# A change to a kernel

A Trainium2 kernel in raw Bass. Each change is traced through the code before it is run; then its result is given, and at the end why.

## The inputs

From the reference program:

~~~python
D_MODEL = 1024
BATCH = 1
SEQ = 256
DEPTH = 2
HEAD_DIM = 64
N_HEADS_DIFF = 4
N_HEADS_FOX = 4
N_HEADS_SB = 4
N_HEADS_DSA = 4
N_IDX_HEADS = 8
IDX_DIM = 64
TOPK_MAX = 256
ROPE_THETA = 500000.0
ROPE_DIM = HEAD_DIM // 4
Q_BLOCK = 128
D_FF = 2816
N_BRANCH = 4
NORM_EPS = 1e-6
SUBLN_EPS = 1e-5
W_DIFF = N_HEADS_DIFF * 2 * HEAD_DIM
W_FOX = N_HEADS_FOX * HEAD_DIM
W_SB = N_HEADS_SB * HEAD_DIM
W_DSA = N_HEADS_DSA * HEAD_DIM
IN_SPLITS = (
    W_DIFF, W_DIFF, W_DIFF,
    W_FOX, W_FOX, W_FOX, N_HEADS_FOX,
    W_SB, W_SB, W_SB,
    W_DSA, W_DSA, W_DSA, N_IDX_HEADS * IDX_DIM, IDX_DIM, N_IDX_HEADS,
)
IN_WIDTH = sum(IN_SPLITS)
DEPTH_2 = 1
CTX_LEN = 256
GRID_W = 64
H_A = 4
DK_A = 128
DV_A = 128
C_A = H_A * DV_A
SHORT_CONV = 5
CHUNK = 64
H_B = 8
N_B = 64
C_B = H_B * N_B
LORA_W = 64
LORA_A = 64
LORA_G = 128
A_COLS = 4 * C_A + 4 * H_A
B_COLS = 3 * C_B + 2 * LORA_W + 2 * LORA_A + LORA_G
IN_COLS = A_COLS + B_COLS + 2 * D_MODEL
N_GROUPS = 4
TOP_K = 2
def setup_inputs(seed=0):
    out = dict(first_inputs(seed))
    for name, value in second_inputs(seed + 1).items():
        if name != "x":
            out[name + "_2"] = value
    return out
def setup_inputs(seed=0):
    import zlib
    import numpy as np
    out = dict(_drawn_inputs(seed))
    spreads = {}
    factors = {'ffn1_norm': 3.379,
     'mix_norm': 2.924,
     'lam_q2': 7.79,
     'lam_k2': 3.192,
     'diff_gain': 5.582,
     'b_gate': 8.0,
     'ffn2_norm': 4.225,
     'ada_b_2': 5.162,
     'norm_mix_g_2': 3.646,
     'gdn_a_log_2': 3.123,
     'gdn_onorm_g_2': 7.61,
     'rwkv_w2_2': 6.528,
     'rwkv_a0_2': 8.0,
     'rwkv_k_k_2': 35.024,
     'rwkv_k_a_2': 4.048,
     'rwkv_lnx_g_2': 64.0,
     'rwkv_lnx_b_2': 64.0,
     'router_grp_b_2': 200.0,
     'router_exp_b_2': 56.832,
     'c_ctx_2': 4.399,
     'norm_ffn_g_2': 8.0,
     'router_grp_2': 4.484,
     'router_exp_2': 4.494,
     'moe_w_gate_2': 4.345,
     'moe_w_up_2': 4.003,
     'moe_w_down_2': 4.021}
    for name, (base, spread) in spreads.items():
        noise = np.random.default_rng([zlib.crc32(name.encode()), seed]).standard_normal(out[name].shape)
        drawn = base * np.exp(spread * noise) if base else spread * noise
        out[name] = __import__('jax').numpy.asarray(drawn.astype(out[name].dtype))
    for name, factor in factors.items():
        out[name] = (out[name] * factor).astype(out[name].dtype)
    return out
~~~

## The kernel

This version passes the check below. Parts that the changes do not touch are left out, as marked.

~~~python
import math
from contextlib import ExitStack
import numpy as np
import concourse.bass as bass
from concourse import mybir
F32 = mybir.dt.float32
F32R = mybir.dt.float32r
I32 = mybir.dt.int32
ALU = mybir.AluOpType
ACT = mybir.ActivationFunctionType
AXX = mybir.AxisListType.X
T = 256
# ... lines 13 to 23 left out
C_RW = 2048
C_IND = 2560
C_NUM = 2562
C_I64, C_P64, C_Q64, C_L64 = 2690, 2754, 3010, 3138
# ... lines 28 to 58 left out
SHARED = {name: sem for sem, names in dict(
# ... lines 60 to 62 left out
    rows="k_rows v_rows rv_rows o_rows u_rows back ob b_rows k_rows_r", h_high="d_high", h_silu="d_silu",
# ... lines 64 to 79 left out
    def did(self, name, *key, by=1):
        count = SHARED.get(name, name)
        self.n[count] = self.n.get(count, 0) + by
        self.value[(name, *key)] = self.n[count]
        return self.sem(name), by
    def at(self, name, *key):
        return self.sem(name), self.known[(name, *key)] if self.known else 1
# ... lines 87 to 91 left out
    def wait_ge(self, sem, value):
        if self.seen.get(id(sem), 0) < value:
            self.engine.wait_ge(sem, value)
            self.seen[id(sem)] = value
# ... lines 96 to 121 left out
STAGE = 24032
def attention_order():
    order, count = [], {"gate": 0, "run": 0}
    last = dict(a=3, b=3, c=3, d=3, score=16, normalise=2)
    def gates(n):
        for _ in range(n):
# ... lines 128 to 130 left out
    def run(units, most, per, beside):
        live, todo = [], list(units)
        beside = [[beside, 0, 0]]
# ... lines 134 to 168 left out
def program(nc, A, out, known):
    stack = ExitStack()
    with stack:
        counts = Counts(nc, stack, known)
        did, at, upto = counts.did, counts.at, counts.upto
        PE, DV, AC, PO, SP = (Queue(x) for x in (nc.tensor, nc.vector, nc.scalar, nc.gpsimd, nc.sync))
        V, S, P, M = nc.vector, nc.scalar, nc.gpsimd, nc.tensor
# ... lines 176 to 190 left out
        def bank(product, *readers, among=every_bank):
            n = bank_at.get(among, 0)
            b = among[n % len(among)]
            bank_at[among] = n + 1
            for mark in bank_free[b]:
                PE.wait_ge(*at(*mark))
            bank_free[b] = readers
            bank_of[product] = b
            return PS[b]
        def ps_of(*product):
            return PS[bank_of[product]]
# ... lines 202 to 209 left out
        def cst(col, n=128):
            return CST[:, col:col + n]
        ident, ones = cst(C_ID), cst(C_ONE)
# ... lines 213 to 216 left out
        def mm(o, lhsT, rhs, start, stop):
            return M.matmul(o, lhsT, rhs, start=start, stop=stop, skip_group_check=True)
# ... lines 219 to 223 left out
        def rows(x):
# ... lines 225 to 317 left out
        class Split:
# ... lines 319 to 321 left out
            def pair(self, h):
                _, k, n, _, _ = self.halves[h]
                return tuple(w[:, h % self.n, 0:k * n].rearrange("p (k n) -> p k n", k=k)
                             for w in (self.wh, self.wl))
            def high(self, upto_half):
                while self.high_at < min(upto_half, len(self.halves)):
                    h = self.high_at
                    key, _, _, of, _ = self.halves[h]
# ... lines 330 to 334 left out
            def low(self, upto_half):
                while self.low_at < min(upto_half, len(self.halves)):
                    h = self.low_at
                    key, _, _, of, _ = self.halves[h]
# ... lines 339 to 361 left out
        ANG = SM[:, 80:96].rearrange("p (t d) -> p t d", t=2)
# ... lines 363 to 366 left out
        RR = SM[:, 128:144].rearrange("p (t d) -> p t d", t=2)
# ... lines 368 to 400 left out
        def turn(product, readers, src, among=every_bank):
# ... lines 402 to 439 left out
        def late_dve():
# ... lines 441 to 469 left out
            for j, shift in enumerate((0.0, 0.25)):
# ... lines 471 to 479 left out
                src = ANG
                for cc in (c1, c2, c3):
# ... lines 482 to 484 left out
                    src = RR
# ... lines 486 to 654 left out
        def mixer(l):
            kept = sb(f"kept{l}", STAGE, [13312])
# ... lines 657 to 756 left out
        def attend(l, PQK, SG, VN, YT):
# ... lines 758 to 803 left out
            def tensor():
# ... lines 805 to 818 left out
                for kind, h, phase in order:
# ... lines 820 to 873 left out
                    elif kind in "abcd" and phase == 3:
                        col, ne, rw, _ = v_of(kind, h)
# ... lines 876 to 937 left out
            def vector():
# ... lines 939 to 959 left out
                for kind, h, phase in order:
# ... lines 961 to 978 left out
                        V.tensor_tensor(Z, Z, ps_of("after", l, h)[:, 0:384], ALU.add).then_inc(*did("stuck_in", l, h))
                    elif kind in "abcd" and phase == 3:
                        _, _, rw, dst = v_of(kind, h)
# ... lines 982 to 1165 left out
        LAT = (0, 1)
# ... lines 1167 to 1252 left out
            scalar()
            vector()
        def bc(mat, n):
            return mat.unsqueeze(1).broadcast_to([128, n, 128])
        def heads4(ps):
            return ps[:, :].rearrange("p (h n) -> p h n", h=4)
# ... lines 1259 to 1264 stand in the diff
                self.ready, self.before, self.used = ready, before, used
            def masked(self, lev):
                if self.d is not None:
                    return self.Am, self.AT, cst(C_L64 + 64 * (6 * self.d + lev), 64).unsqueeze(1).broadcast_to([128, 4, 64])
                both = cst(C_L64, 768).rearrange("p (e l n) -> p e l n", e=2, l=6)[:, :, lev, :]
                return (self.Am.rearrange("p (e c) n -> p e c n", e=2), self.AT.rearrange("p (e c) n -> p e c n", e=2),
                        both.unsqueeze(2).broadcast_to([128, 2, 2, 64]))
            def base_pool(self):
                if self.before:
                    PO.wait_ge(*at(*self.before))
                PO.wait_ge(*at(*self.ready))
                P.tensor_tensor(*self.masked(0), ALU.mult).then_inc(*did("level_a", *self.tag, 0))
            def base_dve(self):
                DV.wait_ge(*at("level_a", *self.tag, 0))
                V.tensor_tensor(self.Mb, self.Am, cst(C_I64, 64).unsqueeze(1).broadcast_to([128, 4, 64]),
                                ALU.add).then_inc(*did("inv_t", *self.tag, 0))
            def base_pe(self, banks):
                ps = bank(("turned", *self.tag), ("inv_own", *self.tag), among=banks)
                pt = bank(("turned_t", *self.tag), ("inv_0", *self.tag), among=banks)
                PE.wait_ge(*at("inv_t", *self.tag, 0))
                for c in range(4):
                    for own, other in HALVES:
                        mm(ps[own, 64 * c:64 * c + 64], self.Mb[own, c, :], cst(C_I64, 64)[own, :], True, True)
                        ins = mm(pt[other, 64 * c:64 * c + 64], cst(C_I64, 64)[own, :], self.Mb[own, c, :], True, True)
                ins.then_inc(*did("turned", *self.tag))
            def base_act(self):
# ... lines 1291 to 1293 left out
                for s, (product, mark) in enumerate((("turned", "inv_own"), ("turned_t", "inv_0"))):
                    S.activation(self.TX[:, s], ps_of(product, *self.tag)[:, 0:256].rearrange("p (c n) -> p c n", c=4),
                                 ACT.Copy).then_inc(*did(mark, *self.tag))
            def level_pool(self, lev):
                PO.wait_ge(*(at("mid", *self.tag, lev - 1) if lev > 1 else at("inv_t", *self.tag, 0)))
                P.tensor_tensor(*self.masked(lev), ALU.mult).then_inc(*did("level_a", *self.tag, lev))
            def mid_pe(self, lev, banks):
                ps = bank(("mid", *self.tag, lev), ("mid_out", *self.tag, lev), among=banks)
                PE.wait_ge(*(at("inv", *self.tag, lev - 1) if lev > 1 else at("inv_0", *self.tag)))
                PE.wait_ge(*at("level_a", *self.tag, lev))
# ... lines 1304 to 1310 stand in the diff
                    AC.wait_ge(*at("inv_t", *self.tag, lev - 1))
                S.activation(self.Mb, ps_of("mid", *self.tag, lev)[:, 0:256].rearrange("p (c n) -> p c n", c=4),
                             ACT.Copy).then_inc(*did("mid_out", *self.tag, lev))
            def level_pe(self, lev, banks):
                if lev < 5 or self.keep == 0:
                    ps = bank(("more", *self.tag, lev), ("inv", *self.tag, lev), among=banks)
                if lev < 5 or self.keep == 1:
                    pt = bank(("more_t", *self.tag, lev), ("inv_t", *self.tag, lev), among=banks)
                PE.wait_ge(*at("mid_out", *self.tag, lev))
                PE.wait_ge(*at("inv_t", *self.tag, lev - 1))
                for c in range(4):
                    for own, other in HALVES:
                        if lev < 5 or self.keep == 0:
                            ins = mm(ps[own, 64 * c:64 * c + 64], self.TX[other, 1, c, :], self.Mb[other, c, :], True, True)
                        if lev < 5 or self.keep == 1:
                            ins = mm(pt[other, 64 * c:64 * c + 64], self.Mb[other, c, :], self.TX[other, 1, c, :], True,
                                     True)
                ins.then_inc(*did("more_t", *self.tag, lev))
            def level_dve(self, lev):
                DV.wait_ge(*at("more_t", *self.tag, lev))
                if lev == 1:
                    DV.wait_ge(*at("inv_0", *self.tag))
                if lev < 5 or self.keep == 0:
                    V.tensor_tensor(self.TX[:, 0], self.TX[:, 0], ps_of("more", *self.tag, lev)[:, 0:256].rearrange(
                        "p (c n) -> p c n", c=4), ALU.add).then_inc(*did("inv", *self.tag, lev))
                if lev < 5 or self.keep == 1:
                    V.tensor_tensor(self.TX[:, 1], self.TX[:, 1], ps_of("more_t", *self.tag, lev)[:, 0:256].rearrange(
                        "p (c n) -> p c n", c=4), ALU.add).then_inc(*did("inv_t", *self.tag, lev))
        class Unit:
            pass
        def gdn_order():
            def prepared(s):
                return [(what, 2 * s + o, 0) for o in range(2) for what in ("wide", "form")] if s < 4 else []
            order = prepared(0)
            for s in range(-1, 4):
                n = 2 * s + 2
                solve, chain, ahead = [], [], prepared(s + 2)
                if s < 3:
                    solve = [("base_a", n, 0), ("base_b", n, 0)]
                    solve += [(half, n, lev) for lev in range(1, 6) for half in ("mid", "more")]
                    solve += [("apply", n, 0), ("apply", n + 1, 0)]
                    ahead = [("scale", n, 0), ("scale", n + 1, 0)] + ahead
                if s >= 0:
                    chain = [(what, 2 * s + o, 0) for o in range(2) for what in ("new", "out", "state")]
                fill = []
                for x in range(6):
                    fill += chain[x:x + 1] + ahead[x:x + 1]
                done = 0
                for x, piece in enumerate(solve):
# ... lines 1360 to 1362 left out
                    done = upto_x
# ... lines 1364 to 1366 left out
        def gdn(area):
            QT, KT, KP, VP = area(0, 4, T), area(1024, 4, 2 * T), area(3072, 8, 2, 128), area(5120, 8, 2, 128)
            ZN, OA = area(7168, 4, 256), area(8192, 4, 256)
            PAD = [area(U0 + 520 * i, 520).rearrange("p (s n) -> p s n", s=2) for i in range(3)]
# ... lines 1371 to 1379 left out
            def by_chunks(name, n, mark, pair):
                for half in range(2):
                    ps = bank(("turned", name, n, half), (mark, n, half))
                    for k in range(4):
                        for (own, _), src in zip(HALVES, pair):
                            at_ = 64 * (4 * half + k)
# ... lines 1386 to 1480 left out
            def conv_dve():
                for n in range(15):
# ... lines 1483 to 1495 left out
                    if n < 12:
# ... lines 1497 to 1502 left out
                        for tap in range(5):
                            wv = vec(R_CV + 12 * tap + 4 * i + j)
                            src = PAD[n % 3][:, 0:ns, tap:tap + T]
# ... lines 1506 to 1531 left out
            solving, others = (0, 1, 2, 3, 4), (5, 6, 7)
# ... lines 1533 to 1593 left out
            def gates_dve():
                dst = G64.rearrange("p i (s o) (e c) -> p e o i s c", o=2, e=2)
                for q in range(2):
                    src = ps_of("re_gate", q)[:, 0:64].rearrange("p (i s o e c) -> p e o i s c", i=2, s=4, o=2, e=2)
# ... lines 1598 to 1751 left out
            def state_pe(u):
# ... lines 1753 to 1756 left out
                ins.then_inc(*did("state", u.n))
            def state_dve(u):
                DV.wait_ge(*at("state", u.n))
# ... lines 1760 to 1772 left out
            def scan_pe():
                for what, n, x in order:
                    u = steps[n]
                    if what == "wide":
                        wide_pe(u)
                    elif what == "form":
                        form_pe(u)
                    elif what == "base_b":
                        for v in (u, steps[n + 1]):
# ... lines 1782 to 1788 stand in the diff
                    elif what == "apply" and n:
                        apply_pe(u)
                    elif what == "new":
                        new_pe(u)
                    elif what == "out" and u.lat:
                        out_pe(u)
                    elif what == "state" and n < 7:
# ... lines 1796 to 1861 left out
            DV.wait_ge(*upto("v"))
            V.tensor_tensor(o8, o8, SS.unsqueeze(2).broadcast_to([128, 8, 128]), ALU.mult).then_inc(*did("v"))
            DV.wait_ge(*upto("v"))
            DV.wait_ge(*upto("onorm"))
            V.tensor_tensor(o8, o8, ONG.unsqueeze(1).broadcast_to([128, 8, 128]), ALU.mult).then_inc(*did("v"))
            DV.wait_ge(*upto("v"))
# ... lines 1868 to 1899 stand in the diff
            RT, KT, VP, KKT = area(1024, 4, T), area(2048, 4, 2 * T), area(4096, 8, 4, 64), area(6144, 4, 2 * T)
            TW, ALO, GLO, YA = area(8192, 2 * T), area(8704, 2 * T), area(9216, T), area(9472, 4, 4, 64)
            U0 = 11520
            low_rank = HB.rearrange("p k n -> p (k n)")
            W2, A2, G2 = (low_rank[:, 512 * i:512 * i + 512] for i in range(3))
            W0 = [low_rank[64 * i:64 * i + 1, 1536:2048] for i in range(2)]
            OMK = SM[:, 1244:1248]
            BON = SM[:, 1248:1264].rearrange("p (k c) -> p k c", k=4)
            PAD = [area(U0 + 516 * i, 516).rearrange("p (s n) -> p s n", s=2) for i in range(3)]
# ... lines 1909 to 2024 left out
            def shift_pool():
                for i in range(3):
                    P.memset(PAD[i], 0.0).then_inc(*did("shift_zero", i))
                for dst, src in ((EARLY[0], A["rwkv_w2_2"][0].rearrange("d r c -> (d r) c")),
# ... lines 2029 to 2031 left out
                    P.dma_start(dst, src).then_inc(*did("low_rank", by=16))
# ... lines 2033 to 2045 left out
            S.activation(W2, EARLY[0], ACT.Copy).then_inc(*did("w2"))
            PO.wait_ge(*upto("low_rank"))
            P.tensor_copy(G2, EARLY[2]).then_inc(*did("g2"))
            DV.wait_ge(*upto("low_rank"))
            V.tensor_copy(A2, EARLY[1])
            for i in range(2):
                ins = V.tensor_copy(W0[i], EARLY[3][64 * i:64 * i + 1, :])
            ins.then_inc(*did("a2"))
            for mark in (("w2",), ("g2",), ("a2",)):
                PE.wait_ge(*at(*mark))
            SG_, PR, E3, IC = area(U0, 512), area(U0, 4, 128), area(U0 + 512, 4, 128), area(U0 + 1024, 4, 128)
            solving, others = (0, 1, 2, 3, 4), (5, 6, 7)
            units = []
            for i in range(8):
                u = Unit()
                s, dr = divmod(i, 2)
                u.first, u.last, u.dr, u.t = s == 0, s == 3, dr, token_tile(dr, s)
                u.lat, u.ts = u.t in LAT, slice(128 * u.t, 128 * u.t + 128)
                u.rr = slice(64 * dr, 64 * dr + 64)
                u.nr = 2 if u.lat else 1
                u.S = area(U0 + 15872 + 256 * dr, 4, 64)
                u.ARR = area(U0 + 1536 + 1024 * (i % 3), 4, 2, 128)
                u.BTT, u.KTT = (area(U0 + 4608 + 1024 * (i % 2) + 512 * x, 4, 128) for x in range(2))
                u.BN, u.KNN = (area(U0 + 6656 + 1024 * (i % 2) + 512 * x, 2, 4, 64) for x in range(2))
                u.MAT = [area(U0 + 8704 + 2048 * (i % 2) + 1024 * o, 4, 4, 64) for o in range(2)]
                u.E1L = SM[:, 1264 + 8 * (i % 3):1272 + 8 * (i % 3)].rearrange("p (c q) -> p c q", q=2)
                u.both = [SM[:, 1288 + 4 * o:1292 + 4 * o] for o in range(2)]
                u.RH, u.UU = ([area(10496 + 512 * x + 256 * o, 4, 64) for o in range(2)] for x in range(2))
                u.q = (0, 1) if dr == 0 else (1, 0)
                u.at64 = [slice(64 * q, 64 * q + 64) for q in u.q]
                u.k = [2 * u.t + q for q in u.q]
                u.other = None if not u.lat or (dr == 0) == (u.t == 0) else {6: 5, 7: 4}[i]
                u.free = ("rw_out", i, 1) if u.last else ("rw_state", i, 1)
                u.inv = []
                for o in range(2):
                    u.inv.append(Inverse64(("r", i, o), dr, 1, u.MAT[o][:, :, 0, :], area(
                        U0 + 12800 + 1024 * (i % 2) + 512 * o, 2, 4, 64), area(U0 + 14848 + 256 * o, 4, 64), area(
                        U0 + 15360 + 256 * o, 4, 64), ("masked", i, o, 1), ("mid", "r", i - 1, o, 5) if i else None,
                        ("uu_in", i - 2, o) if i > 1 else None))
                units.append(u)
            order = rwkv_order()
# ... lines 2087 to 2203 stand in the diff
                            AC.wait_ge(*at("cums", i - 1, 1))
                            if units[i - 1].lat:
                                AC.wait_ge(*at("bon_in", i - 1))
                        AC.wait_ge(*at("w_in", i))
                        S.activation(SG_, ps_of("w_in", i), ACT.Sigmoid).then_inc(*did("w_sig", i))
                    elif what == "prep" and x == 1:
                        if i:
                            AC.wait_ge(*at("bt0", i - 1))
                        AC.wait_ge(*at("ic_in", i))
                        for c in range(4):
                            ins = S.activation(IC[:, c, :], ps_of("ic_in", i)[:, 128 * c:128 * c + 128], ACT.Sigmoid,
                                               bias=vec(R_A0 + 4 * u.dr + c))
                        ins.then_inc(*did("ic", i))
                        AC.wait_ge(*at("ic", i))
                        if i > 1:
                            AC.wait_ge(*at("k_in", i - 2))
                            AC.wait_ge(*at("pair", i - 2, 1, 1))
# ... lines 2221 to 2224 left out
                    elif what == "prep" and x == 2:
                        if i:
                            AC.wait_ge(*at("kt", i - 1))
                        if i > 2:
                            AC.wait_ge(*at(*units[i - 3].free))
                        for p in range(2):
                            pv = ps_of("cums", i, p).rearrange("p (c s n) -> p c s n", c=2, s=2)
                            AC.wait_ge(*at("cums", i, p))
# ... lines 2233 to 2235 left out
                    elif what == "rows":
                        if i > 1:
                            AC.wait_ge(*at("rw_state", i - 2, 1))
                        AC.wait_ge(*at("k_in", i))
                        S.activation(u.BN, ps_of("b_in", i).rearrange("p (o c n) -> p o c n", o=2, c=4),
                                     ACT.Copy).then_inc(*did("b_rows", i))
                        S.activation(u.KNN, ps_of("k_in", i).rearrange("p (o c n) -> p o c n", o=2, c=4),
                                     ACT.Copy).then_inc(*did("k_rows_r", i))
                    elif what == "base_b":
                        for v in u.inv:
                            v.base_act()
                    elif what == "mid":
                        for v in u.inv:
                            v.mid_act(x)
                    elif what == "early":
                        if i:
                            AC.wait_ge(*at("uu_in", i - 1, x))
                        AC.wait_ge(*at("rh_in", i, x))
                        S.activation(u.RH[x], ps_of("rh_in", i, x)[:, 0:256].rearrange("p (c n) -> p c n", c=4),
                                     ACT.Copy).then_inc(*did("rh", i, x))
                    elif what == "solved":
                        if i:
                            AC.wait_ge(*at(*(units[i - 1].free if x or not units[i - 1].last else ("rw_state", i - 1, 0))))
                        AC.wait_ge(*at("uu_in", i, x))
# ... lines 2260 to 2266 stand in the diff
                        if i > 2:
                            DV.wait_ge(*at(*units[i - 3].free))
                        V.tensor_copy(u.E1L, u.ARR.rearrange("p c s (q n) -> p c s q n", q=2)[
                            :, :, 1, :, 63 if u.dr == 0 else 0]).then_inc(*did("e1l", i))
                        V.scalar_tensor_tensor(out=u.ARR[:, :, 0, :], in0=u.ARR[:, :, 0, :], scalar=-1.0, in1=KKT[:, :, u.ts],
                                               op0=ALU.mult, op1=ALU.mult)
                        if u.lat:
                            DV.wait_ge(*at("e1l", i))
                            V.tensor_tensor(u.ARR[:, :, 1, :], u.ARR[:, :, 1, :], RT[:, :, u.ts], ALU.mult)
                        DV.wait_ge(*at("bt0", i))
                        V.tensor_tensor(u.BTT, u.BTT, E3, ALU.mult).then_inc(*did("bt", i))
                    elif what == "prep" and x == 4:
                        DV.wait_ge(*at("kt0", i))
                        V.tensor_tensor(u.KTT, u.KTT, KT[:, :, u.ts], ALU.mult).then_inc(*did("v"))
                        DV.wait_ge(*upto("v"))
                        if u.lat:
# ... lines 2283 to 2285 left out
                            ins.then_inc(*did("pr", i))
                    elif what == "prep" and x == 5:
                        b4, p4 = BON[:, 2 * u.t:2 * u.t + 2, :], ps_of("bon_in", i)[:, 0:8].rearrange("p (q c) -> p q c", q=2)
                        DV.wait_ge(*at("bon_in", i))
                        if u.other is None:
                            V.tensor_copy(b4, p4).then_inc(*did("bon", i))
                        else:
                            DV.wait_ge(*at("bon", u.other))
                            V.tensor_tensor(b4, b4, p4, ALU.add).then_inc(*did("bon", i))
                    elif what == "prep" and x == 6:
                        V.tensor_tensor(u.KTT, u.KTT, E3, ALU.mult).then_inc(*did("kt", i))
                    elif what == "products":
                        if i > 1:
                            DV.wait_ge(*at("level_a", *units[i - 2].inv[x].tag, 5))
                            DV.wait_ge(*(at("rw_out", i - 2, x) if units[i - 2].lat else at("rh_in", i - 2, x)))
                        pair = cst(C_P64 + 128 * u.dr, 64 * u.nr).unsqueeze(1).broadcast_to([128, 4, 64 * u.nr])
                        for b in range(2):
                            o = u.MAT[x][:, 2 * b:2 * b + 2].rearrange("p c (i s) n -> p (c i) (s n)", i=2)[:, :, 0:64 * u.nr]
                            DV.wait_ge(*at("pair", i, x, b))
                            V.tensor_tensor(o, ps_of("pair", i, x, b)[:, 0:256 * u.nr].rearrange("p (a n) -> p a n", a=4),
                                            pair, ALU.mult).then_inc(*did("masked", i, x, b))
# ... lines 2307 to 2312 left out
                    elif what == "solved" and not (u.last and x):
                        if i > 1 or x:
                            DV.wait_ge(*at("rw_s", *(before(i, x))))
# ... lines 2316 to 2319 left out
                    elif what == "out" and u.lat:
                        y = YA[:, u.k[x], :, :]
                        src = ps_of("rw_out", i, x)[:, 0:256].rearrange("p (c n) -> p c n", c=4)
                        DV.wait_ge(*at("rw_out", i, x))
                        if u.other is None:
                            V.tensor_copy(y, src).then_inc(*did("ya", i, x))
                        else:
                            DV.wait_ge(*at("ya", u.other, 1))
                            V.tensor_tensor(y, y, src, ALU.add).then_inc(*did("ya", i, x))
                    elif what == "state" and not (u.last and x):
                        pv = ps_of("rw_state", i, x)[:, 0:256].rearrange("p (c n) -> p c n", c=4)
                        keep = u.both[u.dr].unsqueeze(2).broadcast_to([128, 4, 64])
                        DV.wait_ge(*at("rw_state", i, x))
                        DV.wait_ge(*at("both", i, x))
                        if u.first and x == 0:
                            V.tensor_tensor(u.S, pv, keep, ALU.mult).then_inc(*did("rw_s", i, x))
                        else:
                            DV.wait_ge(*at("rw_s", *before(i, x)))
                            V.tensor_tensor(u.S, u.S, pv, ALU.add).then_inc(*did("v"))
# ... lines 2339 to 2345 stand in the diff
                            PO.wait_ge(*at("k_in", i - 2))
                            PO.wait_ge(*at("pair", i - 2, 1, 1))
                        PO.wait_ge(*at("ic", i))
                        P.tensor_tensor(u.BTT, IC, KKT[:, :, u.ts], ALU.mult).then_inc(*did("bt0", i))
                    elif what == "base_a":
                        for v in u.inv:
                            v.base_pool()
                    elif what == "mid":
                        for v in u.inv:
# ... lines 2355 to 2360 left out
        def merge(area):
            U0 = 11520
            OAT, OBT, VP, GLO = area(0, 4, T), area(1024, 4, T), area(4096, 16, 64), area(9216, T)
            YA = area(9472, 4, 256)
# ... lines 2365 to 2687 left out
        def gathered(area, UT, rank, cmb):
# ... lines 2689 to 2703 left out
            work, kept = (0, 1, 2, 3), (4, 5, 6, 7)
# ... lines 2705 to 2831 left out
        def dense(area, cmb):
# ... lines 2833 to 2848 left out
            work, kept = (0, 1, 2, 3), (4, 5, 6, 7)
# ... lines 2850 to 2997 left out
    for _ in range(2):
# ... lines 2999 to 3005 left out
~~~

## The check

Each version is built for the chip and then run in the instruction-level simulator with its race detector on. The run must end, and the outputs must be finite and agree with the reference within bounds. A version can fail by a data race, a semaphore race, a deadlock, NaN or inf, wrong values, a read of memory that it has not written, or a refusal by the build. The simulator fills memory that was never written with NaN and refuses most reads of bytes that still belong to an earlier tile.

## Change 1, to the kernel above

~~~diff
--- before.py
+++ after.py
@@ -1259,6 +1259,15 @@
         def token_tile(d, s):
             return ((2, 3, 0, 1), (3, 2, 1, 0))[d][s]
         HALVES = ((slice(0, 64), slice(64, 128)), (slice(64, 128), slice(0, 64)))
+        def beside(*pieces):
+            live = list(pieces)
+            while live:
+                for piece in list(live):
+                    if next(piece, "end") == "end":
+                        live.remove(piece)
+        def one_by_one(pieces):
+            for piece in pieces:
+                yield from piece
         class Inverse64:
             def __init__(self, tag, d, keep, AT_, TX, Mb, Am, ready, before, used):
                 self.tag, self.d, self.keep, self.AT, self.TX, self.Mb, self.Am = tag, d, keep, AT_, TX, Mb, Am
@@ -1304,7 +1313,9 @@
                 for c in range(4):
                     for own, other in HALVES:
                         ins = mm(ps[other, 64 * c:64 * c + 64], self.Am[own, c, :], self.TX[own, 0, c, :], True, True)
-                ins.then_inc(*did("mid", *self.tag, lev))
+                    if c == 3:
+                        ins.then_inc(*did("mid", *self.tag, lev))
+                    yield
             def mid_act(self, lev):
                 AC.wait_ge(*at("mid", *self.tag, lev))
                 if lev > 1:
@@ -1782,7 +1793,7 @@
                             v.inv.base_pe(solving)
                     elif what == "mid":
                         for v in (u, steps[n + 1]):
-                            v.inv.mid_pe(x, solving)
+                            beside(v.inv.mid_pe(x, solving))
                     elif what == "more":
                         for v in (u, steps[n + 1]):
                             v.inv.level_pe(x, solving)
@@ -1868,32 +1879,27 @@
             V.tensor_tensor(OA, OA, ZN, ALU.mult).then_inc(*did("o_gated"))
             everyone(("o_gated",))
         def rwkv_order():
-            def prepared(i):
-                if i > 7:
-                    return []
-                return [("prep", i, x) for x in range(7) if x != 5 or token_tile(i % 2, i // 2) in LAT]
-            order = prepared(0) + [("products", 0, o) for o in range(2)]
+            def prepared(i, *xs):
+                return [((("prep", i, x)),) for x in xs if i < 8 and (x != 5 or token_tile(i % 2, i // 2) in LAT)]
+            def solve(i, what, lev):
+                return [(what, i, lev)] if 0 <= i < 8 else []
+            def unit(i, what, x):
+                return [(what, i, x)] if 0 <= i < 8 else []
+            order = prepared(0, *range(7)) + [(("products", 0, o),) for o in range(2)]
             for i in range(-1, 8):
-                solve, ahead, chain = [], prepared(i + 2), []
-                if i < 7:
-                    solve = [("base_a", i + 1, 0), ("base_b", i + 1, 0)]
-                    solve += [(half, i + 1, lev) for lev in range(1, 6) for half in ("mid", "more")]
-                if i >= 0:
-                    chain = [(what, i, o) for o in range(2) for what in ("early", "solved", "out", "state")]
-                fill = []
-                for n in range(8):
-                    fill += chain[n:n + 1] + ahead[n:n + 1]
-                if i < 7:
-                    fill.append(("rows", i + 1, 0))
-                if i < 6:
-                    fill += [("products", i + 2, o) for o in range(2)]
-                done = 0
-                for n, piece in enumerate(solve):
-                    order.append(piece)
-                    upto_n = (n + 1) * len(fill) // len(solve)
-                    order += fill[done:upto_n]
-                    done = upto_n
-                order += fill[done:]
+                n, p = i + 1, i + 2
+                slot = [solve(n, "base_a", 0)] + prepared(p, 0)
+                slot += [solve(n, "base_b", 0)]
+                slot += [solve(n, "mid", 1) + unit(n, "rows", 0), unit(i, "solved", 0), solve(n, "more", 1)]
+                slot += prepared(p, 1)
+                slot += [solve(n, "mid", 2) + unit(i, "state", 0)] + prepared(p, 2)
+                slot += [solve(n, "more", 2), unit(i, "early", 1) + unit(i, "out", 0), solve(n, "mid", 3)]
+                slot += prepared(p, 3, 4)
+                slot += [unit(i, "solved", 1), solve(n, "more", 3)] + prepared(p, 5, 6)
+                slot += [solve(n, "mid", 4) + unit(i, "state", 1), solve(n, "more", 4)]
+                slot += [unit(n, "early", 0) + unit(i, "out", 1), solve(n, "mid", 5) + unit(p, "products", 0)]
+                slot += [unit(p, "products", 1), solve(n, "more", 5)]
+                order += [tuple(x) for x in slot if x]
             return order
         def rwkv(area):
             OA, OAT = area(8192, 4, 2, 128), area(0, 4, T)
@@ -2087,117 +2093,134 @@
             def before(i, o):
                 return (i, 0) if o else (i - 2, 1)
             def scan_pe():
-                for what, i, x in order:
-                    u = units[i]
-                    if what == "prep" and x == 0:
-                        ps = bank(("w_in", i), ("w_sig", i), among=others)
-                        mm(ps[:, :], TW[u.rr, u.ts], W2[u.rr, :], True, False)
-                        mm(ps[:, :], ones[64 * u.dr:64 * u.dr + 1, :], W0[u.dr], False, True).then_inc(*did("w_in", i))
-                    elif what == "prep" and x == 1:
-                        ps = bank(("ic_in", i), ("ic", i), among=others)
-                        for c in range(4):
-                            ins = mm(ps[:, 128 * c:128 * c + 128], A2[u.rr, 128 * c:128 * c + 128], ALO[u.rr, u.ts],
-                                     True, True)
-                        ins.then_inc(*did("ic_in", i))
-                    elif what == "prep" and x == 2:
-                        PE.wait_ge(*at("w_sig", i))
-                        for p in range(2):
-                            ps = bank(("cums", i, p), ("exps", i, p), among=others)
-                            for c in range(2):
-                                ins = mm(ps[:, 256 * c:256 * c + 256], SG_[:, 128 * (2 * p + c):128 * (2 * p + c) + 128],
-                                         cst(C_RW + 256 * u.dr, 256), True, True)
-                            ins.then_inc(*did("cums", i, p))
-                    elif what == "prep" and x == 5:
-                        ps = bank(("bon_in", i), ("bon", i), among=others)
-                        PE.wait_ge(*at("pr", i))
-                        for q in range(2):
-                            for c in range(4):
-                                for own, _ in HALVES:
-                                    ins = mm(ps[own, 4 * q + c:4 * q + c + 1], PR[own, c, 64 * q:64 * q + 64],
-                                             ones[own, 0:1], True, True)
-                        ins.then_inc(*did("bon_in", i))
-                    elif what == "rows":
-                        pb = bank(("b_in", i), ("b_rows", i), among=others)
-                        pk = bank(("k_in", i), ("k_rows_r", i), among=others)
-                        PE.wait_ge(*at("bt", i))
-                        PE.wait_ge(*at("kt", i))
-                        for o in range(2):
-                            for c in range(4):
-                                at_ = slice(256 * o + 64 * c, 256 * o + 64 * c + 64)
-                                for ps, src in ((pb, u.BTT), (pk, u.KTT)):
-                                    for own, _ in HALVES:
-                                        ins = mm(ps[own, at_], src[own, c, u.at64[o]], cst(C_I64, 64)[own, :], True, True)
-                        ins.then_inc(*did("k_in", i))
-                    elif what == "products":
-                        PE.wait_ge(*at("bt", i))
-                        PE.wait_ge(*at("kt", i))
-                        for b in range(2):
-                            ps = bank(("pair", i, x, b), ("masked", i, x, b), among=others)
-                            for c in range(2):
-                                for j, src in enumerate((u.BTT, u.KTT)):
-                                    a = 64 * u.nr * (2 * c + j)
-                                    for own, _ in HALVES:
-                                        ins = mm(ps[own, a:a + 64 * u.nr].rearrange("p (s n) -> p s n", s=u.nr),
-                                                 src[own, 2 * b + c, u.at64[x]],
-                                                 u.ARR[own, 2 * b + c, 0:u.nr, u.at64[x]], True, True)
-                            ins.then_inc(*did("pair", i, x, b))
-                    elif what == "base_b":
-                        for v in u.inv:
-                            v.base_pe(solving)
-                    elif what == "mid":
-                        for v in u.inv:
-                            v.mid_pe(x, solving)
-                    elif what == "more":
-                        for v in u.inv:
-                            v.level_pe(x, solving)
-                    elif what == "early":
-                        fresh = u.first and x == 0
-                        ps = bank(("rh_in", i, x), ("rh", i, x), among=others)
-                        PE.wait_ge(*at("masked", i, x, 1))
-                        if not fresh:
-                            PE.wait_ge(*at("rw_s", *before(i, x)))
-                        for c in range(4):
-                            if not fresh:
-                                for own, other in HALVES:
-                                    mm(ps[other, 64 * c:64 * c + 64], u.ARR[own, c, 0, u.at64[x]], u.S[own, c, :], True,
-                                       False)
-                            for own, other in HALVES:
-                                ins = mm(ps[other, 64 * c:64 * c + 64], u.MAT[x][own, c, 2, :], VP[own, u.k[x], c, :],
-                                         fresh, True)
-                        ins.then_inc(*did("rh_in", i, x))
-                    elif what == "solved":
-                        ps = bank(("uu_in", i, x), ("uu", i, x), among=others)
-                        PE.wait_ge(*at("rh", i, x))
-                        PE.wait_ge(*at("inv_t", *u.inv[x].tag, 5))
-                        for c in range(4):
-                            for own, other in HALVES:
-                                ins = mm(ps[own, 64 * c:64 * c + 64], u.inv[x].TX[other, 1, c, :], u.RH[x][other, c, :],
-                                         True, True)
-                        ins.then_inc(*did("uu_in", i, x))
-                    elif what == "out" and u.lat:
-                        ps = bank(("rw_out", i, x), ("ya", i, x), among=others)
-                        PE.wait_ge(*at("uu", i, x))
+                for together in order:
+                    beside(*(pairs_pe(*piece) for piece in together))
+            def pairs_pe(what, i, x):
+                u = units[i]
+                if what == "prep" and x == 0:
+                    ps = bank(("w_in", i), ("w_sig", i), among=others)
+                    mm(ps[:, :], TW[u.rr, u.ts], W2[u.rr, :], True, False)
+                    mm(ps[:, :], ones[64 * u.dr:64 * u.dr + 1, :], W0[u.dr], False, True).then_inc(*did("w_in", i))
+                elif what == "prep" and x == 1:
+                    ps = bank(("ic_in", i), ("ic", i), among=others)
+                    for c in range(4):
+                        ins = mm(ps[:, 128 * c:128 * c + 128], A2[u.rr, 128 * c:128 * c + 128], ALO[u.rr, u.ts],
+                                 True, True)
+                    ins.then_inc(*did("ic_in", i))
+                elif what == "prep" and x == 2:
+                    PE.wait_ge(*at("w_sig", i))
+                    for p in range(2):
+                        ps = bank(("cums", i, p), ("exps", i, p), among=others)
+                        for c in range(2):
+                            ins = mm(ps[:, 256 * c:256 * c + 256], SG_[:, 128 * (2 * p + c):128 * (2 * p + c) + 128],
+                                     cst(C_RW + 256 * u.dr, 256), True, True)
+                        ins.then_inc(*did("cums", i, p))
+                elif what == "prep" and x == 5:
+                    ps = bank(("bon_in", i), ("bon", i), among=others)
+                    PE.wait_ge(*at("pr", i))
+                    for q in range(2):
                         for c in range(4):
                             for own, _ in HALVES:
-                                mm(ps[own, 64 * c:64 * c + 64], u.ARR[own, c, 1, u.at64[x]], u.S[own, c, :], True, False)
-                            for own, _ in HALVES:
-                                mm(ps[own, 64 * c:64 * c + 64], u.MAT[x][own, c, 3, :], VP[own, u.k[x], c, :], False, False)
-                            for own, _ in HALVES:
-                                ins = mm(ps[own, 64 * c:64 * c + 64], u.MAT[x][own, c, 1, :], u.UU[x][own, c, :], False,
-                                         True)
-                        ins.then_inc(*did("rw_out", i, x))
-                    elif what == "state" and not (u.last and x):
-                        ps = bank(("rw_state", i, x), ("rw_s", i, x), among=others)
-                        PE.wait_ge(*at("uu", i, x))
-                        PE.wait_ge(*at("k_rows_r", i))
+                                ins = mm(ps[own, 4 * q + c:4 * q + c + 1], PR[own, c, 64 * q:64 * q + 64],
+                                         ones[own, 0:1], True, True)
+                    ins.then_inc(*did("bon_in", i))
+                elif what == "rows":
+                    pb = bank(("b_in", i), ("b_rows", i), among=others)
+                    pk = bank(("k_in", i), ("k_rows_r", i), among=others)
+                    PE.wait_ge(*at("bt", i))
+                    PE.wait_ge(*at("kt", i))
+                    for o in range(2):
                         for c in range(4):
-                            for own, _ in HALVES:
-                                mm(ps[own, 64 * c:64 * c + 64], u.KNN[own, x, c, :], VP[own, u.k[x], c, :], True, False)
-                            for own, _ in HALVES:
-                                ins = mm(ps[own, 64 * c:64 * c + 64], u.BN[own, x, c, :], u.UU[x][own, c, :], False, True)
-                        ins.then_inc(*did("rw_state", i, x))
+                            at_ = slice(256 * o + 64 * c, 256 * o + 64 * c + 64)
+                            for ps, src in ((pb, u.BTT), (pk, u.KTT)):
+                                for own, _ in HALVES:
+                                    ins = mm(ps[own, at_], src[own, c, u.at64[o]], cst(C_I64, 64)[own, :], True, True)
+                                if (o, c) == (1, 3) and src is u.KTT:
+                                    ins.then_inc(*did("k_in", i))
+                                yield
+                elif what == "products":
+                    PE.wait_ge(*at("bt", i))
+                    PE.wait_ge(*at("kt", i))
+                    for b in range(2):
+                        ps = bank(("pair", i, x, b), ("masked", i, x, b), among=others)
+                        for c in range(2):
+                            for j, src in enumerate((u.BTT, u.KTT)):
+                                a = 64 * u.nr * (2 * c + j)
+                                for own, _ in HALVES:
+                                    ins = mm(ps[own, a:a + 64 * u.nr].rearrange("p (s n) -> p s n", s=u.nr),
+                                             src[own, 2 * b + c, u.at64[x]],
+                                             u.ARR[own, 2 * b + c, 0:u.nr, u.at64[x]], True, True)
+                                if c and j:
+                                    ins.then_inc(*did("pair", i, x, b))
+                                yield
+                elif what == "base_b":
+                    for v in u.inv:
+                        v.base_pe(solving)
+                elif what == "mid":
+                    yield from one_by_one(v.mid_pe(x, solving) for v in u.inv)
+                elif what == "more":
+                    for v in u.inv:
+                        v.level_pe(x, solving)
+                elif what == "early":
+                    fresh = u.first and x == 0
+                    ps = bank(("rh_in", i, x), ("rh", i, x), among=others)
+                    PE.wait_ge(*at("masked", i, x, 1))
+                    if not fresh:
+                        PE.wait_ge(*at("rw_s", *before(i, x)))
+                    for c in range(4):
+                        if not fresh:
+                            for own, other in HALVES:
+                                mm(ps[other, 64 * c:64 * c + 64], u.ARR[own, c, 0, u.at64[x]], u.S[own, c, :], True,
+                                   False)
+                            yield
+                        for own, other in HALVES:
+                            ins = mm(ps[other, 64 * c:64 * c + 64], u.MAT[x][own, c, 2, :], VP[own, u.k[x], c, :],
+                                     fresh, True)
+                        if c == 3:
+                            ins.then_inc(*did("rh_in", i, x))
+                        yield
+                elif what == "solved":
+                    ps = bank(("uu_in", i, x), ("uu", i, x), among=others)
+                    PE.wait_ge(*at("rh", i, x))
+                    PE.wait_ge(*at("inv_t", *u.inv[x].tag, 5))
+                    for c in range(4):
+                        for own, other in HALVES:
+                            ins = mm(ps[own, 64 * c:64 * c + 64], u.inv[x].TX[other, 1, c, :], u.RH[x][other, c, :],
+                                     True, True)
+                        if c == 3:
+                            ins.then_inc(*did("uu_in", i, x))
+                        yield
+                elif what == "out" and u.lat:
+                    ps = bank(("rw_out", i, x), ("ya", i, x), among=others)
+                    PE.wait_ge(*at("uu", i, x))
+                    for c in range(4):
+                        for own, _ in HALVES:
+                            mm(ps[own, 64 * c:64 * c + 64], u.ARR[own, c, 1, u.at64[x]], u.S[own, c, :], True, False)
+                        yield
+                        for own, _ in HALVES:
+                            mm(ps[own, 64 * c:64 * c + 64], u.MAT[x][own, c, 3, :], VP[own, u.k[x], c, :], False, False)
+                        yield
+                        for own, _ in HALVES:
+                            ins = mm(ps[own, 64 * c:64 * c + 64], u.MAT[x][own, c, 1, :], u.UU[x][own, c, :], False,
+                                     True)
+                        if c == 3:
+                            ins.then_inc(*did("rw_out", i, x))
+                        yield
+                elif what == "state" and not (u.last and x):
+                    ps = bank(("rw_state", i, x), ("rw_s", i, x), among=others)
+                    PE.wait_ge(*at("uu", i, x))
+                    PE.wait_ge(*at("k_rows_r", i))
+                    for c in range(4):
+                        for own, _ in HALVES:
+                            mm(ps[own, 64 * c:64 * c + 64], u.KNN[own, x, c, :], VP[own, u.k[x], c, :], True, False)
+                        yield
+                        for own, _ in HALVES:
+                            ins = mm(ps[own, 64 * c:64 * c + 64], u.BN[own, x, c, :], u.UU[x][own, c, :], False, True)
+                        if c == 3:
+                            ins.then_inc(*did("rw_state", i, x))
+                        yield
             def scan_act():
-                for what, i, x in order:
+                for what, i, x in (piece for together in order for piece in together):
                     u = units[i]
                     if what == "prep" and x == 0:
                         if i:
@@ -2260,7 +2283,7 @@
                         S.activation(u.UU[x], ps_of("uu_in", i, x)[:, 0:256].rearrange("p (c n) -> p c n", c=4),
                                      ACT.Copy).then_inc(*did("uu", i, x))
             def scan_dve():
-                for what, i, x in order:
+                for what, i, x in (piece for together in order for piece in together):
                     u = units[i]
                     if what == "prep" and x == 3:
                         DV.wait_ge(*at("exps", i, 1))
@@ -2339,7 +2362,7 @@
                             DV.wait_ge(*upto("v"))
                             V.tensor_tensor(u.S, u.S, keep, ALU.mult).then_inc(*did("rw_s", i, x))
             def scan_pool():
-                for what, i, x in order:
+                for what, i, x in (piece for together in order for piece in together):
                     u = units[i]
                     if what == "prep" and x == 3:
                         if i > 1:
~~~

### Trace

1. Hunks in order.
- Hunk 1 adds `beside`, which advances several generators in turn, and `one_by_one`.
- Hunk 2 makes `mid_pe` a generator. It yields after each `c` and increments `mid` at `c == 3`.
- Hunk 3 drains that generator in the first scan with `beside(v.inv.mid_pe(x, solving))`.
- Hunk 4 rewrites `rwkv_order`. The order becomes a list of tuples of pieces, and `early`, `solved`, `out` and `state` are moved relative to each other.
- Hunk 5 turns the tensor-queue body into `pairs_pe`. It yields inside `rows`, `products`, `mid`, `early`, `solved`, `out` and `state`, on banks `others` (5, 6, 7) and `solving` (0 to 4).
- Hunks 6 to 8 make the ACT, DVE and Pool loops flatten the tuples.

2. Does the nesting of the new order hold? `((("prep", i, x)),)` is a 1-tuple holding one triple. `solve(...)` and `unit(...)` return lists of triples, and `tuple(x) for x in slot if x` drops the empty ones. `pairs_pe(*piece)` and `for what, i, x in (...)` both receive triples. Pieces with no yield end at their first `next`. `beside` copies `live` before removing. This closes.

3. Are increments attached to the last matmul of each product? In `rows`, the condition `(o, c) == (1, 3) and src is u.KTT` selects the final pair, after all `pb` matmuls. In `products`, `c and j` is the last pair of a bank. In `out`, `c == 3` follows the third group. The Trainium skill states that matmuls start and complete in program order, so one increment on the last covers the product. This closes.

4. Can two interleaved pieces share a bank, so that one `start` clears the other's bits? At most two `others` banks are taken in one slot (`early` + `out`, `rows`, or `products`) out of three. The two `mid` products take consecutive banks of five. No wrap occurs inside a slot, and within a bank the `start` and its accumulating partners stay consecutive for each `c`, as in `early`. The skill's warning about two open groups in one bank × quadrant is not met. This closes.

5. Can a wait of the second piece depend on the completion of the first? `rows` waits for `bt` and `kt` of unit n, produced one iteration earlier. `state(i,0)` waits for `uu(i,0)` and `k_rows_r(i)`, from earlier slots. `out(i,0)` waits for `uu(i,0)`, also earlier. `products(p,0)` waits for `bt` and `kt` of p, set at `prep` 3 and 6, earlier in the same iteration. No cycle shows.

6. Do buffers reused on other engines remain protected, now that `out` follows `state`? `u.UU[1]` is rewritten by ACT at `solved(i,1)` after `uu_in(i,1)`. The tensor queue issues that after `out(i-1,1)`, so the in-order matmuls protect it. `u.ARR` for p is rewritten after `cums(p)`, issued after `out(p-3,1)`. `u.MAT` is guarded by `rw_out(i-2,x)` in `products`. These close.

7. What of `u.S`, one buffer per direction: `u.S = area(U0 + 15872 + 256 * dr, 4, 64)`? Its reader is `mm(ps[own, ...], u.ARR[own, c, 1, u.at64[x]], u.S[own, c, :], True, False)` in `out`. Its writer is DVE at `state`: `V.tensor_tensor(u.S, u.S, pv, ALU.add)`, then the multiply by `keep` that increments `rw_s`. The old chain was `("early", "solved", "out", "state")` for each o. There `rw_state(i,o)` completed after the `out` reads, so DVE's wait for `rw_state` protected the old state. The new slots are:
- `mid 2 + state(i,0)`, and later `early(i,1) + out(i,0)`
- `mid 4 + state(i,1)`, then `more 4`, then `early(n,0) + out(i,1)`

Both `out` pieces now follow their own `state`.

8. First trips: at i = -1 `unit` returns empty lists. For i = 0 to 3, `token_tile` gives tiles 2, 3, 3, 2, which are outside `LAT = (0, 1)`. `u.lat` is then false and `out` does nothing. The first `out` that runs is at i = 4 (s = 2, tile 0).

9. i = 4, x = 0. The tensor queue issues `state(4,0)`. DVE updates S and increments `rw_s(4,0)`. Then `early(4,1)` is primed first by `beside`, and its wait `PE.wait_ge(*at("rw_s", *before(i, x)))` is for (4, 0). `out(4,0)` starts after that wait, so its S read is ordered after the update. It multiplies by the state at the end of chunk 0 where the passing order used the state at its start. The values going into `YA` are therefore wrong on every schedule, but this pair is not a race.

10. i = 4, x = 1. `u.last` is false (s = 2), so `state(4,1)` runs. Its DVE part waits for `rw_state(4,1)`, `both(4,1)` and `rw_s(4,0)`, then writes S twice. Is there any wait on the tensor queue between `state(4,1)` and `out(4,1)` that covers those writes?
- `more(5,4)` waits for `mid_out(5,·,4)` (ACT) and `inv_t(5,·,3)`. DVE produces the latter at `more` 3, ahead of its `state(4,1)`.
- `early(5,0)` waits for `masked(5,0,1)`, done in the previous iteration, and `rw_s(3,1)`, the other direction's earlier value.
- `out(4,1)` waits for `uu(4,1)`, which ACT produced before `state(4,1)`.

11. Could a bank wait supply the missing order? The `others` allocations near the end of iteration 4 are `uu_in(4,1)`, `bon_in(6)` (tile 1 is in LAT), `rw_state(4,1)`, `rh_in(5,0)`, `rw_out(4,1)`. With three banks, `rh_in(5,0)` reuses the bank of `uu_in(4,1)` and waits for `uu` from ACT. `rw_out(4,1)` reuses that of `bon_in(6)` and waits for `bon(6)`, from DVE at `prep` 5, before `state(4,1)`. Only `products(6,0)`, one slot later, reuses the `rw_state(4,1)` bank and waits for `rw_s(4,1)`. In `solving`, six products rotate over five banks for each level. The `more` 4 products reuse banks read at `more` 3 or at `mid` 4. None needs DVE's `state(4,1)`.

12. In the reverse direction, DVE's S write waits only for `rw_state(4,1)`, issued before `out(4,1)`. Neither side waits for the other. The read of S by the tensor queue and the two DVE writes of the same SBUF bytes are unordered. The skill states that engines run in parallel and synchronise only through semaphores. The same holds for i = 5. For i = 6 and 7, `state` with x = 1 is skipped by `not (u.last and x)`.

13. Weighing. Two faults follow from moving `out` behind `state`: `out(i,0)` certainly reads an already updated S from i = 4 on, and `out(4,1)` and `out(5,1)` race with DVE's update of S. The comparison of values comes only after the run, whereas the race detector meets the unordered S accesses during it. No semaphore wait among those printed covers the pair. The forecast is a data race on `u.S`, with wrong values behind it had the detector been silent.

Verdict before the run: it fails with a data race (chance of passing: 3 in 100).

### Result

The version failed with a data race.

~~~text
RaceCondition: Single-core race (core 0)
READ(AR2_14889) without proper synchronization with prior op WRITE(AR2_14889) which is DVE instruction #1837, but this READ is only synchronized with DVE instructions through #1834.
Prior Instruction I-23593 : DVE TensorTensor wait:S[s_v]>=283 out=[dt.float32@AR2_14889_set+27392:[[28160, 128], [1, 256]]] in=[dt.float32@AR2_14889_set+27392:[[28160, 128], [1, 256]], dt.float32@SM_54_set+1288:[[1300, 128], [1, 4], [0, 64]]] op=AluOpType.mult  update:S[s_rw_s]++1
Current Instruction I-21452 :  PE Matmult wait:S[s_rw_v]>=36 out=[dt.float32@ps5_set:[[512, 64], [1, 64]]] in=[dt.float32@AR2_14889_set+27392:[[28160, 64], [1, 64]], dt.float32@AR2_14889_set+14272:[[28160, 64], [1, 64]]] start_tensor_calc=True stop_tensor_calc=False tile_size=(64, 64) tile_position=(0, 0) 
~~~

## Trying a fix

Steps 10 to 12 found it: offset 27392 is `u.S` for direction 0, and 14272 is `u.ARR` of unit 4, x = 1. DVE #1837 is the `rw_s` multiply, while the PE read knows only #1834. Each `out` needs to precede its `state`.

~~~diff
--- before.py
+++ after.py
@@ -1892,11 +1892,11 @@
                 slot += [solve(n, "base_b", 0)]
                 slot += [solve(n, "mid", 1) + unit(n, "rows", 0), unit(i, "solved", 0), solve(n, "more", 1)]
-                slot += prepared(p, 1)
+                slot += prepared(p, 1) + [unit(i, "out", 0)]
                 slot += [solve(n, "mid", 2) + unit(i, "state", 0)] + prepared(p, 2)
-                slot += [solve(n, "more", 2), unit(i, "early", 1) + unit(i, "out", 0), solve(n, "mid", 3)]
+                slot += [solve(n, "more", 2), unit(i, "early", 1), solve(n, "mid", 3)]
                 slot += prepared(p, 3, 4)
-                slot += [unit(i, "solved", 1), solve(n, "more", 3)] + prepared(p, 5, 6)
+                slot += [unit(i, "solved", 1), solve(n, "more", 3)] + prepared(p, 5, 6) + [unit(i, "out", 1)]
                 slot += [solve(n, "mid", 4) + unit(i, "state", 1), solve(n, "more", 4)]
-                slot += [unit(n, "early", 0) + unit(i, "out", 1), solve(n, "mid", 5) + unit(p, "products", 0)]
+                slot += [unit(n, "early", 0), solve(n, "mid", 5) + unit(p, "products", 0)]
                 slot += [unit(p, "products", 1), solve(n, "more", 5)]
                 order += [tuple(x) for x in slot if x]
~~~

Both `out` pieces now end before their `state` begins, so DVE's wait for `rw_state` covers every read of the old `u.S`, and the values are right again. `early` has already waited for the preceding `rw_s`. The bank rotation in `others` shifts, but each reused bank waits for a reader of an earlier piece, so no cycle appears. The remaining risk is a reuse in left-out lines that the new order exposes. Chance of passing: 87 in 100.

The patched version passed the check.

The run confirms that with each `out` issued before its `state` the race is gone and the values agree; the patched version was not run on a chip. It cures the fault, since DVE's wait for `rw_state` now follows the reads of the old state. It gives up the overlap of `out` with `early`: each `out` stands in a slot of its own. The two placements were not tested apart.

## Why change 1 failed

The rule is that a read of the old value has to be ordered before the write in place: the Trainium skill says engines run in parallel and synchronise only through semaphores. Before the change, `out` stood ahead of `state` on the tensor queue, so DVE's wait for `rw_state` covered the read.

By the code a chip would be harmed too: `out(4,0)` reads the updated state on every schedule (not run).

The trace in hindsight. The forecast was right, by the real cause. Steps 10 to 12 decided it.

False: step 1, "Hunks 6 to 8": the diff has seven hunks, and the ACT loop is flattened at the end of hunk 5, the DVE loop in hunk 6 and the Pool loop in hunk 7. Step 7 names `out` as the reader of `u.S`, but `early` reads it too, behind its own wait for `rw_s`. Step 8, "at i = -1 `unit` returns empty lists": that holds for the calls with `i`, but those with `n` and `p` place `rows` and `early` of unit 0 and `products` of unit 1. Step 11, "six products rotate over five banks for each level": six holds for levels 1 to 4, but level 5 has four with `keep` 1. Step 12, "waits only for `rw_state(4,1)`": it also waits for `both(4,1)` and `rw_s(4,0)`, as step 10 says.

The result settles the doubt about a covering wait at `out(4,1)`. The wrong values of step 9 follow from the code, but the race ended the run before any comparison; the patched version, with `out` before `state` for both chunks, agrees with the reference.

To carry over. When pieces of a scan are reordered, check every reader that needs the old value of a state buffer updated in place: its read must be ordered before the update, here by being issued before the product whose completion releases the update. Otherwise it may race or read the wrong state.
